# Closing stage of the decoder step: earlier transposes back to token order, and the final normalisation split into two row groups

A Trainium2 kernel in raw Bass, reviewed for correctness before it was run.

## The reference

~~~python
import math
import jax, jax.numpy as jnp
from jax import lax
import numpy as np
D_MODEL = 2048
BATCH = 1
SEQ = 512
DEPTH = 1
DEC_BATCH = 8
DEC_SEQ = 8
PAST_LEN = 512
PAGE_SIZE = 128
N_ATT_HEADS = 8
ATT_HEAD_DIM = 128
ATT_WIDTH = N_ATT_HEADS * ATT_HEAD_DIM
N_IDX_HEADS = 16
IDX_DIM = 64
TOPK_MAX = 256
N_SSM_HEADS = 16
SSM_HEAD_DIM = 64
SSM_WIDTH = N_SSM_HEADS * SSM_HEAD_DIM
N_SSM_GROUPS = 2
SSM_STATE = 128
CONV_W = 4
CONV_DIM = SSM_WIDTH + 2 * N_SSM_GROUPS * SSM_STATE
SSD_CHUNK = 128
MIX_WIDTH = ATT_WIDTH + SSM_WIDTH
IN_WIDTH = 3 * ATT_WIDTH + N_IDX_HEADS * IDX_DIM + IDX_DIM + N_IDX_HEADS + SSM_WIDTH + CONV_DIM + N_SSM_HEADS
FFN_HIDDEN = -(-8 * D_MODEL // (3 * 256)) * 256
N_BUCKETS = 32
MAX_DISTANCE = 128
NORM_EPS = 1e-6
PROMPT_QBLOCK = 64
SAMPLE_QBLOCK = 1
kernel_name = "hymba_dsa_ssd_decoder_step"
def _split_points():
    sizes = [ATT_WIDTH, ATT_WIDTH, ATT_WIDTH, N_IDX_HEADS * IDX_DIM, IDX_DIM, N_IDX_HEADS,
             SSM_WIDTH, CONV_DIM, N_SSM_HEADS]
    return [int(s) for s in np.cumsum(sizes)[:-1]]
def rmsnorm(x, g):
    xf = x.astype(jnp.float32)
    y = xf * lax.rsqrt(jnp.mean(xf * xf, axis=-1, keepdims=True) + NORM_EPS)
    return (y * g.astype(jnp.float32)).astype(x.dtype)
def t5_bucket(rel):
    max_exact = N_BUCKETS // 2
    relf = jnp.maximum(rel, 1).astype(jnp.float32)
    large = max_exact + (jnp.log(relf / max_exact) / math.log(MAX_DISTANCE / max_exact)
                         * (N_BUCKETS - max_exact)).astype(jnp.int32)
    large = jnp.minimum(large, N_BUCKETS - 1)
    return jnp.where(rel < max_exact, rel, large)
def indexer_topk(qi, w, kidx, qpos, topk):
    s = jax.nn.relu(jnp.einsum('bqhd,bld->bqhl', qi, kidx))
    score = jnp.einsum('bqhl,bqh->bql', s, w).astype(jnp.float32)
    allowed = jnp.arange(kidx.shape[1], dtype=jnp.int32)[None, :] <= qpos[:, None]
    score = jnp.where(allowed[None], score, -jnp.inf)
    _, idx = lax.top_k(score, topk)
    return idx
def sparse_attend(q, k_sel, v_sel, idx, qpos, rel_bias):
    logits = jnp.einsum('bqhd,bqkhd->bqhk', q, k_sel).astype(jnp.float32) * (ATT_HEAD_DIM ** -0.5)
    rel = qpos[None, :, None] - idx
    bias = rel_bias[t5_bucket(jnp.maximum(rel, 0))]
    logits = logits + jnp.moveaxis(bias, -1, 2).astype(jnp.float32)
    logits = jnp.where((rel >= 0)[:, :, None, :], logits, -jnp.inf)
    p = jax.nn.softmax(logits, axis=-1)
    return jnp.einsum('bqhk,bqkhd->bqhd', p.astype(v_sel.dtype), v_sel)
def _gather_rows(a, i):
    return jax.vmap(lambda ab, ib: ab[ib])(a, i)
def dsa_prompt(q, k, v, qi, w, kidx, rel_bias):
    B, S = q.shape[:2]
    topk = min(TOPK_MAX, S // 4)
    nb = S // PROMPT_QBLOCK
    def blk(xs):
        qb, qib, wb, qpos = xs
        idx = indexer_topk(qib, wb, kidx, qpos, topk)
        return sparse_attend(qb, _gather_rows(k, idx), _gather_rows(v, idx), idx, qpos, rel_bias)
    to_blocks = lambda a: jnp.moveaxis(a.reshape(B, nb, PROMPT_QBLOCK, *a.shape[2:]), 1, 0)
    qpos = jnp.arange(S, dtype=jnp.int32).reshape(nb, PROMPT_QBLOCK)
    out = lax.map(blk, (to_blocks(q), to_blocks(qi), to_blocks(w), qpos))
    return jnp.moveaxis(out, 0, 1).reshape(B, S, ATT_WIDTH)
def dsa_sample(q, k_new, v_new, qi, w, kidx_new, cache_k, cache_v, cache_kidx, page_table, rel_bias):
    B, T = q.shape[:2]
    n_pages = page_table.shape[1]
    past = n_pages * PAGE_SIZE
    kidx_past = cache_kidx[page_table].reshape(B, past, IDX_DIM)
    kidx_all = jnp.concatenate([kidx_past, kidx_new], axis=1)
    topk = min(TOPK_MAX, (past + T) // 4)
    def gather(cache, new, idx):
        in_past = idx < past
        pidx = jnp.minimum(idx, past - 1)
        phys = jnp.take_along_axis(page_table, (pidx // PAGE_SIZE).reshape(B, -1), axis=1).reshape(idx.shape)
        rows_past = cache[phys, pidx % PAGE_SIZE]
        rows_new = _gather_rows(new, jnp.clip(idx - past, 0, T - 1))
        return jnp.where(in_past[..., None, None], rows_past, rows_new)
    nb = T // SAMPLE_QBLOCK
    def blk(xs):
        qb, qib, wb, qpos = xs
        idx = indexer_topk(qib, wb, kidx_all, qpos, topk)
        return sparse_attend(qb, gather(cache_k, k_new, idx), gather(cache_v, v_new, idx), idx, qpos, rel_bias)
    to_blocks = lambda a: jnp.moveaxis(a.reshape(B, nb, SAMPLE_QBLOCK, *a.shape[2:]), 1, 0)
    qpos = (past + jnp.arange(T, dtype=jnp.int32)).reshape(nb, SAMPLE_QBLOCK)
    out = lax.map(blk, (to_blocks(q), to_blocks(qi), to_blocks(w), qpos))
    return jnp.moveaxis(out, 0, 1).reshape(B, T, ATT_WIDTH)
def causal_conv(xbc, conv_w, conv_b, prefix):
    T = xbc.shape[1]
    xp = jnp.concatenate([prefix.astype(xbc.dtype), xbc], axis=1)
    out = conv_b + sum(xp[:, j:j + T] * conv_w[j] for j in range(CONV_W))
    return jax.nn.silu(out), xp[:, -(CONV_W - 1):]
def ssd_scan(x, dt, A, Bm, Cm, h0, chunk):
    Bsz, T = x.shape[:2]
    nc = T // chunk
    rep = N_SSM_HEADS // N_SSM_GROUPS
    f32 = jnp.float32
    Bh = jnp.repeat(Bm.astype(f32), rep, axis=2)
    Ch = jnp.repeat(Cm.astype(f32), rep, axis=2)
    a = dt * A
    to_chunks = lambda t: jnp.moveaxis(t.reshape(Bsz, nc, chunk, *t.shape[2:]), 1, 0)
    causal = jnp.tril(jnp.ones((chunk, chunk), dtype=bool))
    def step(h, xs):
        xc, dtc, ac, Bc, Cc = xs
        acum = jnp.cumsum(ac, axis=1)
        seg = acum[:, :, None, :] - acum[:, None, :, :]
        decay = jnp.exp(jnp.where(causal[None, :, :, None], seg, -jnp.inf))
        cb = jnp.einsum('bihn,bjhn->bijh', Cc, Bc)
        y_intra = jnp.einsum('bijh,bjh,bjhp->bihp', cb * decay, dtc, xc)
        y_inter = jnp.einsum('bihn,bhpn->bihp', Cc, h) * jnp.exp(acum)[..., None]
        last = acum[:, -1]
        wts = jnp.exp(last[:, None, :] - acum) * dtc
        h_new = h * jnp.exp(last)[..., None, None] + jnp.einsum('bjh,bjhn,bjhp->bhpn', wts, Bc, xc)
        return h_new, y_intra + y_inter
    h_fin, ys = lax.scan(step, h0.astype(f32),
                         (to_chunks(x.astype(f32)), to_chunks(dt), to_chunks(a), to_chunks(Bh), to_chunks(Ch)))
    y = jnp.moveaxis(ys, 0, 1).reshape(Bsz, T, N_SSM_HEADS, SSM_HEAD_DIM)
    return y, h_fin
def layer(x, att_fn, conv_prefix, h0, chunk, norm_attn, w_in, idx_k_norm, conv_w, conv_b,
          dt_bias, a_log, d_skip, ssm_norm, w_out, norm_ffn, w_gate, w_up, w_down):
    B, T, _ = x.shape
    u = rmsnorm(x, norm_attn)
    proj = u @ w_in
    q, k, v, qi, ki, wi, z, xbc, dtr = jnp.split(proj, _split_points(), axis=-1)
    q = q.reshape(B, T, N_ATT_HEADS, ATT_HEAD_DIM)
    k = k.reshape(B, T, N_ATT_HEADS, ATT_HEAD_DIM)
    v = v.reshape(B, T, N_ATT_HEADS, ATT_HEAD_DIM)
    qi = qi.reshape(B, T, N_IDX_HEADS, IDX_DIM)
    ki = rmsnorm(ki, idx_k_norm)
    att = att_fn(q, k, v, qi, wi, ki)
    xc, conv_tail = causal_conv(xbc, conv_w, conv_b, conv_prefix)
    xs = xc[..., :SSM_WIDTH].reshape(B, T, N_SSM_HEADS, SSM_HEAD_DIM)
    Bm = xc[..., SSM_WIDTH:SSM_WIDTH + N_SSM_GROUPS * SSM_STATE].reshape(B, T, N_SSM_GROUPS, SSM_STATE)
    Cm = xc[..., SSM_WIDTH + N_SSM_GROUPS * SSM_STATE:].reshape(B, T, N_SSM_GROUPS, SSM_STATE)
    dt = jax.nn.softplus(dtr.astype(jnp.float32) + dt_bias.astype(jnp.float32))
    A = -jnp.exp(a_log.astype(jnp.float32))
    y, h_fin = ssd_scan(xs, dt, A, Bm, Cm, h0, chunk)
    y = (y + d_skip.astype(jnp.float32)[:, None] * xs.astype(jnp.float32)).astype(x.dtype)
    y = rmsnorm(y.reshape(B, T, SSM_WIDTH) * jax.nn.silu(z), ssm_norm)
    h = x + jnp.concatenate([att, y], axis=-1) @ w_out
    f = rmsnorm(h, norm_ffn)
    h = h + (jax.nn.silu(f @ w_gate) * (f @ w_up)) @ w_down
    return h, k, v, ki, conv_tail, h_fin.astype(h0.dtype)
def setup_inputs(seed: int = 0) -> dict:
    key = jax.random.key(seed)
    ks = jax.random.split(key, 24)
    f32 = jnp.float32
    n_pages = PAST_LEN // PAGE_SIZE
    used = DEC_BATCH * n_pages
    n_phys = used + max(1, used // 4)
    nrm = lambda k, shape, s: s * jax.random.normal(k, shape, f32)
    dt0 = jnp.exp(jax.random.uniform(ks[14], (DEPTH, N_SSM_HEADS), f32, math.log(1e-3), math.log(1e-1)))
    return {
        "x_prompt": nrm(ks[0], (BATCH, SEQ, D_MODEL), 1.0),
        "x_sample": nrm(ks[1], (DEC_BATCH, DEC_SEQ, D_MODEL), 1.0),
        "cache_k": nrm(ks[2], (DEPTH, n_phys, PAGE_SIZE, N_ATT_HEADS, ATT_HEAD_DIM), 1.0),
        "cache_v": nrm(ks[3], (DEPTH, n_phys, PAGE_SIZE, N_ATT_HEADS, ATT_HEAD_DIM), 1.0),
        "cache_kidx": nrm(ks[4], (DEPTH, n_phys, PAGE_SIZE, IDX_DIM), 1.0),
        "state_conv": nrm(ks[5], (DEPTH, DEC_BATCH, CONV_W - 1, CONV_DIM), 1.0),
        "state_ssm": nrm(ks[6], (DEPTH, DEC_BATCH, N_SSM_HEADS, SSM_HEAD_DIM, SSM_STATE), 0.1),
        "page_table": jax.random.permutation(ks[7], n_phys)[:used].reshape(DEC_BATCH, n_pages).astype(jnp.int32),
        "rel_bias": nrm(ks[8], (N_BUCKETS, N_ATT_HEADS), 0.5),
        "norm_attn": 1.0 + nrm(ks[9], (DEPTH, D_MODEL), 0.02),
        "w_in": nrm(ks[10], (DEPTH, D_MODEL, IN_WIDTH), D_MODEL ** -0.5),
        "idx_k_norm": 1.0 + nrm(ks[11], (DEPTH, IDX_DIM), 0.02),
        "conv_w": nrm(ks[12], (DEPTH, CONV_W, CONV_DIM), CONV_W ** -0.5),
        "conv_b": nrm(ks[13], (DEPTH, CONV_DIM), 0.02),
        "dt_bias": dt0 + jnp.log(-jnp.expm1(-dt0)),
        "a_log": jnp.log(jax.random.uniform(ks[15], (DEPTH, N_SSM_HEADS), f32, 1.0, 16.0)),
        "d_skip": 1.0 + nrm(ks[16], (DEPTH, N_SSM_HEADS), 0.1),
        "ssm_norm": 1.0 + nrm(ks[17], (DEPTH, SSM_WIDTH), 0.02),
        "w_out": nrm(ks[18], (DEPTH, MIX_WIDTH, D_MODEL), MIX_WIDTH ** -0.5),
        "norm_ffn": 1.0 + nrm(ks[19], (DEPTH, D_MODEL), 0.02),
        "w_gate": nrm(ks[20], (DEPTH, D_MODEL, FFN_HIDDEN), D_MODEL ** -0.5),
        "w_up": nrm(ks[21], (DEPTH, D_MODEL, FFN_HIDDEN), D_MODEL ** -0.5),
        "w_down": nrm(ks[22], (DEPTH, FFN_HIDDEN, D_MODEL), FFN_HIDDEN ** -0.5),
        "norm_final": 1.0 + nrm(ks[23], (D_MODEL,), 0.02),
    }
def reference(x_prompt, x_sample, cache_k, cache_v, cache_kidx, state_conv, state_ssm, page_table,
              rel_bias, norm_attn, w_in, idx_k_norm, conv_w, conv_b, dt_bias, a_log, d_skip, ssm_norm,
              w_out, norm_ffn, w_gate, w_up, w_down, norm_final):
    hp, hs = x_prompt, x_sample
    kp, vp, kip, cp, sp = [], [], [], [], []
    ksm, vsm, kism, csm, ssm_s = [], [], [], [], []
    zero_conv = jnp.zeros((x_prompt.shape[0], CONV_W - 1, CONV_DIM), x_prompt.dtype)
    zero_ssm = jnp.zeros((x_prompt.shape[0], N_SSM_HEADS, SSM_HEAD_DIM, SSM_STATE), state_ssm.dtype)
    for l in range(DEPTH):
        wl = (norm_attn[l], w_in[l], idx_k_norm[l], conv_w[l], conv_b[l], dt_bias[l], a_log[l],
              d_skip[l], ssm_norm[l], w_out[l], norm_ffn[l], w_gate[l], w_up[l], w_down[l])
        att_p = lambda q, k, v, qi, wi, ki: dsa_prompt(q, k, v, qi, wi, ki, rel_bias)
        hp, k1, v1, ki1, c1, s1 = layer(hp, att_p, zero_conv, zero_ssm, SSD_CHUNK, *wl)
        ck, cv, cki = cache_k[l], cache_v[l], cache_kidx[l]
        att_s = lambda q, k, v, qi, wi, ki: dsa_sample(q, k, v, qi, wi, ki, ck, cv, cki, page_table, rel_bias)
        hs, k2, v2, ki2, c2, s2 = layer(hs, att_s, state_conv[l], state_ssm[l], hs.shape[1], *wl)
        kp.append(k1); vp.append(v1); kip.append(ki1); cp.append(c1); sp.append(s1)
        ksm.append(k2); vsm.append(v2); kism.append(ki2); csm.append(c2); ssm_s.append(s2)
    y_prompt = rmsnorm(hp, norm_final)
    y_sample = rmsnorm(hs, norm_final)
    return (y_prompt, y_sample,
            jnp.stack(kp), jnp.stack(vp), jnp.stack(kip), jnp.stack(cp), jnp.stack(sp),
            jnp.stack(ksm), jnp.stack(vsm), jnp.stack(kism), jnp.stack(csm), jnp.stack(ssm_s))
_drawn_inputs = setup_inputs
def setup_inputs(seed=0):
    import zlib
    import numpy as np
    out = dict(_drawn_inputs(seed))
    spreads = {}
    factors = {'idx_k_norm': 7.59,
     'ssm_norm': 4.72,
     'norm_ffn': 4.594,
     'norm_final': 8.25,
     'rel_bias': 3.072}
    for name, (base, spread) in spreads.items():
        noise = np.random.default_rng([zlib.crc32(name.encode()), seed]).standard_normal(out[name].shape)
        drawn = base * np.exp(spread * noise) if base else spread * noise
        out[name] = __import__('jax').numpy.asarray(drawn.astype(out[name].dtype))
    for name, factor in factors.items():
        out[name] = (out[name] * factor).astype(out[name].dtype)
    return out
~~~

## The kernel before

This version passed the check below.

Parts that the change does not touch are left out, as marked.

~~~python
import math
import numpy as np
import concourse.bass as bass
from concourse import mybir
from contextlib import ExitStack
F32 = mybir.dt.float32
F32R = mybir.dt.float32r
I32 = mybir.dt.int32
ALU = mybir.AluOpType
ACT = mybir.ActivationFunctionType
AX = mybir.AxisListType
P = 128
DM = 2048
KT = DM // P
NP, NB, NQ = 512, 8, 8
NS = NB * NQ
NT = NP + NS
HALF = NT // 2
NH, DH = 8, 128
NI, DI = 16, 64
NM, DS = 16, 64
CONV = 1536
QKV, QI0, KI0, Z0, XB0, DT0 = 1024, 3072, 4096, 4176, 5200, 6736
HID = 5632
NG = HID // 512
PAST, PAGE = 512, 128
TOPK_P, TOPK_S = 128, 130
MASKED = -3.0e38
BIG = 1.0e30
REL = 384
SCALE = DH ** -0.5
EPS = 1e-6
def build(nc, I, O):
    ctx = ExitStack()
    with ctx:
# ... lines 36 to 46 left out
        def sem(name):
            return ctx.enter_context(nc.semaphore(name))
        def scratch(name, shape):
            return nc.dram_tensor(name, shape, F32).ap()
        AH = sb("AH", [P, KT, NT], F32R)
        AL = sb("AL", [P, KT, NT], F32R)
        WRAW = sb("WRAW", [P, 4, KT * P])
        WH = sb("WH", [P, 2, 8, P], F32R)
        WL = sb("WL", [P, 2, 8, P], F32R)
# ... lines 56 to 66 left out
        PT_OFF = [0, 128, 384, 768]
        XR = sb("XR", [P, KT, NT], at=side)
# ... lines 69 to 165 left out
        SET = 2 * 8 * HALF * 4
# ... lines 167 to 184 left out
        H = [sb(f"H{i}", [P, 2, 4, NT], F32R, at=low + 3 * i * SET) for i in range(2)]
        XD = sb("XD", [P, KT, NT], at=low + SET)
# ... lines 187 to 195 left out
        PS = ctx.enter_context(nc.psum_tensor("PS", [P, 8, 512], F32))
        G = [PS[:, 2 * i:2 * i + 2, :] for i in range(2)]
        B = [PS[:, 4 + i, :] for i in range(4)]
        F = [PS[:, 3 * i:3 * i + 3, :] for i in range(2)]
# ... lines 200 to 306 left out
        def wait(eng, name):
            b, n = use[name]
            eng.wait_ge(full[b], n + 1)
        def given(eng, name):
            b, n = use[name]
            eng.wait_ge(free[b], n + 1)
# ... lines 313 to 315 left out
        TF = T3 + KT
        CD = C3 + 2 * KT
        NPAIR = HID // P
        NALL = NPAIR + 16
        NPROD = 7 * NALL
        LOOP0 = 12
        G0, NL = 8, NG - 8
        TL, CL = TF + 16 * (NL - 1), CD + 8 * (NL - 1)
        FIRST = (NPAIR, NPAIR + 8)
        seq = [(q, j) for q in range(NALL) for j in range(7)]
        seq[0:7] = [(0, j) for j in (0, 3, 1, 2, 4, 5, 6)]
        POS = {v: c for c, v in enumerate(seq)}
        ADD = {v: n + 1 for n, v in enumerate(v for v in seq if v[1] in (1, 4, 5, 6))}
        KEEP = {v: n + 1 for n, v in enumerate(v for v in seq if v[1] in (0, 2, 3))}
        RAW = {}
# ... lines 331 to 335 left out
        D_AT = {1: 0, 2: 1}
        LOADS = 16 * 7
        ATT_FIRST = (0, 2, 1, 3)
        NCONST = 13
        OPERANDS = ("x00", "x10", "t2", "t1", "t3", "x11", "t4")
        op_in, OP_BASE = x_in + kc_in[0:2], (16,) * 5 + (128,) * 2
        PAIR_COL = [QI0 + 256 * p for p in range(4)] + [Z0 + 256 * p for p in range(4)] + [XB0 + 256 * p for p in range(6)]
        w_v = I["w_in"].rearrange("(k p) n -> p k n", p=P)
        def y_tok(t):
            return y_out[:, t, :] if t < 4 else y_outs[:, :]
        @block.sync
        def _(sp):
            def const(dst, src, slow=False):
                sp.dma_start(dst, src, allow_slow_non_contiguous=slow).then_inc(s["c_in"], 16)
            for t in range(4):
# ... lines 351 to 446 left out
            def load_mamba(i):
                one = lambda ap: ap.then_inc(s["ssm_in"], 16)
                rows = lambda t, n: bass.AP(t.tensor, n * (P * NT), [[NT, P], [1, NT]])
                sp.dma_start(xs[:, :], rows(xcS, i)).then_inc(s["xs_in"], 16)
# ... lines 451 to 472 left out
            def load_v(a, b, rows):
                for j in range(4):
                    sp.dma_start(vca[:, b, j, :], I["cache_v"][bass.ds(rows[j], PAGE), bass.ds(a * DH, DH)]).then_inc(s["vca_in"], 16)
            def load_mix(n, lo, hi):
                sp.dma_start(mx[:, lo:hi, :], mixS[lo:hi].rearrange("k p n -> p k n")).then_inc(mx_in[n], 16)
            def load_kx(b):
                sp.wait_ge(kca_in[b % 2], 256 * 7 + 64 * (b // 2))
# ... lines 480 to 635 left out
            for q in range(2, NPAIR):
                load_weights(q)
                if q % 2:
                    store_hidden(q // 2 - 1)
            for e, q in enumerate(FIRST):
                load_weights(q)
                if e == 0:
# ... lines 643 to 674 left out
            sp.wait_ge(xr_st[0], 16 * 16)
            sp.dma_start(XD[:, 12:14, :], xrS[12:14].rearrange("k p n -> p k n")).then_inc(xd_in[3], 16)
            slot_free(NALL - 1)
            to_slot(1, down_rows(G0, 1))
            sp.wait_ge(s["p_done"], NPROD)
            load_hidden(G0 + 1, 1)
            store_sums(NALL - 1)
            sp.wait_ge(xr_st[1], 16 * 16)
            sp.dma_start(XD[:, 14:16, :], xrS[14:16].rearrange("k p n -> p k n")).then_inc(xd_in[3], 16)
            sp.dma_start(gfin[:, :], I["norm_final"].partition_broadcast(P)).then_inc(s["gf_in"], 16)
            sp.wait_ge(s["w_lo"], CD + 4)
            to_slot(0, down_rows(G0 + 1, 0))
            sp.wait_ge(s["w_lo"], CD + 8)
            to_slot(1, down_rows(G0 + 1, 1))
            for g in range(2, NL):
                sp.wait_ge(s["hl_done"], 4 * g - 4)
                load_hidden(G0 + g, g % 2)
                for d in range(2):
                    sp.wait_ge(s["w_lo"], CD + 8 * g + 4 * d - 4)
                    to_slot(d, down_rows(G0 + g, d))
            sp.wait_ge(s["tail_out"], 32)
            for n, t in enumerate((0, 2, 1, 3, 4)):
                sp.wait_ge(s["ya_scaled" if t in (2, 3) else "y_scaled"], (1, 2, 1, 2, 3)[t])
                src = y_tok(t)
                sp.dma_start(O["y_prompt"][t * P:(t + 1) * P, :] if t < 4 else O["y_sample"], src).then_inc(s["y_out"], 16)
            sp.wait_ge(s["y_out"], 80)
        def upper(act, c, raw, half, w=P):
            if not (isinstance(c, int) and c < 2):
                act.wait_ge(s["w_used"], c - 1)
            nc.scalar.copy(WH[:, half, :, 0:w], raw[:, 8 * half:8 * half + 8, :]).then_inc(s["w_hi"], 1)
        def lower(pool, c, raw, half, w=P):
            pool.wait_ge(s["w_hi"], c + 1)
            nc.gpsimd.tensor_tensor(WL[:, half, :, 0:w], raw[:, 8 * half:8 * half + 8, :], WH[:, half, :, 0:w].bitcast(F32), ALU.subtract).then_inc(s["w_lo"], 1)
        def w_down_half(pslot, h):
            return WRAW[:, 2 * pslot:2 * pslot + 2, :].rearrange("p s c -> p (s c)").rearrange("p (k c) -> p k c", c=1024)[:, :, 256 * h:256 * h + 256]
        def as_down(w, half):
            return w[:, half, :, :].rearrange("p (k t) c -> p k (t c)", t=2)
        def upper_p(act, c, h, f, down, slot=None):
            if slot == 3:
                nc.scalar.copy(W3[:, 0, :, :], raw_pair((1, 0)[f % 2], h // 2)[:, 8 * (h % 2):8 * (h % 2) + 8, :]).then_inc(s["w_hi"], 1)
                return
            act.wait_ge(s["w_used"], c - 1)
            if slot is not None:
                nc.scalar.copy(WH[:, slot, :, :], raw_pair((1, 0)[f % 2], h // 2)[:, 8 * (h % 2):8 * (h % 2) + 8, :]).then_inc(s["w_hi"], 1)
# ... lines 719 to 755 left out
        BANK = (0, 1, 0, 2, 0, 2, 0)
        @block.gpsimd
        def _(pool):
# ... lines 759 to 768 left out
            for h in range(4):
                lower_p(pool, C3 + h, ATT_FIRST[h], 0, False, (0, 1, 3, 1)[h])
            for h in range(4):
                lower_p(pool, C3 + 4 + h, h, 1, False)
# ... lines 773 to 795 left out
        def _(pe):
# ... lines 797 to 807 left out
            for h in range(2):
                half_unit(pe, h, h, 0, 112, ready=lambda k: pe.wait_ge(s["a_lo"], k + 1))
            def inverse_rms():
                pe.wait_ge(s["init"], 3)
# ... lines 812 to 1186 left out
            def mamba_step(d, k):
# ... lines 1188 to 1190 left out
                for wt, act in ((wh, AH), (wh, AL), (wl, AH)):
                    for h in range(2):
                        last = mm(G[(T3 + d) % 2][:, h, 0:HALF], wt[:, k - 8, :], act[:, k, h * HALF:(h + 1) * HALF], start=False, stop=(k == KT - 1 and wt is wl))
                if k == KT - 1:
                    last.then_inc(s["w_used"], 1)
# ... lines 1196 to 1218 left out
            def seventh(c, q, j, r, up):
# ... lines 1220 to 1231 left out
                last.then_inc(s["p_done"], 1)
            for c, (q, j) in enumerate(seq):
                if c == 0:
                    pe.wait_ge(s["tile_taken"], T3 + KT)
# ... lines 1236 to 1238 left out
                    norm_sum()
                if q in FIRST:
                    pe.wait_ge(s["x_lo"], 7 * FIRST.index(q) + 7 + j + 1)
                seventh(c, q, j, c % 3, q % 2)
            def group_pe(g, b, after=None):
                pe.wait_ge(s["hl_done"], 4 * g + 4)
                for h in range(8):
                    down_half(8 * g + (CD + h), h % 2, 16 * g + (TF + 2 * h), 2 * h, H[b])
                    if after:
                        after(h)
            group_pe(0, 0)
            group_pe(NL - 2, 1)
            def back(m):
                pe.wait_ge(s["tile_taken"], TL + 4 * m + 4)
                for t in range(5):
                    name = ("y", m, t)
                    rows = P if t < 4 else NS
                    claim(pe, name)
                    for j in range(4):
                        last = tr(bank(name)[0:rows, j * P:(j + 1) * P], XD[:, 4 * m + j, t * P:t * P + rows], ident[:, :])
                    made(last, name)
            group_pe(NL - 1, 0, lambda h: back((h - 3) // 2) if h in (3, 5, 7) else None)
            back(3)
        @block.scalar
        def _(act):
            copy, actv = nc.scalar.copy, nc.scalar.activation
            act.dma_start(ident[:, :], I["ident"]).then_inc(s["id_in"], 16)
            act.dma_start(WRAW[:, 0, 0:KT * 112], I["w_side"]).then_inc(w_in[0], 32)
            act.dma_start(g_attn[:, :], I["norm_attn"]).then_inc(s["g_in"], 16)
            def token_squares(t):
                rows = P if t < 4 else NS
                act.wait_ge(x_in[t], 16)
                if t:
                    act.wait_ge(s["ssx_done"], t)
                actv(WRAW[0:rows, 1, :], xin[0:rows, t, :], ACT.Square, accum_out=ssx[0:rows, t:t + 1]).then_inc(s["ssx_done"], 1)
            for n in range(0, 20, 2):
                t, c = n // 4, n % 4
                rows = P if t < 4 else NS
                wait(act, ("x", n))
                ins = copy(XR[:, 4 * c:4 * c + 4, t * P:t * P + rows], bank(("x", n))[:, 0:4 * rows].rearrange("p (a b) -> p a b", a=4))
                taken(ins, ("x", n))
                if n == 10:
                    act.wait_ge(w_in[0], 32)
# ... lines 1282 to 1284 left out
            for k in range(KT):
                if k % 4 == 0:
                    act.wait_ge(free[k // 4], 5)
                actv(AH[:, k, :], XR[:, k, :], ACT.Copy, scale=g_attn[:, k:k + 1]).then_inc(s["a_hi"], 1)
            def hi(c):
                p, j, h = (c + 2) // 4, (c - 2) % 4 // 2, c % 2
                if (c - 2) % 4 == 0:
                    act.wait_ge(w_in[p % 2], 16 * (p // 2 + 2) if p % 2 == 0 else 16 * (p // 2 + 1))
                upper(act, c, raw_pair(p % 2, j), h)
            token_squares(0)
            hi(2)
            for t in range(1, 4):
                token_squares(t)
            hi(3)
            token_squares(4)
            act.wait_ge(s["init"], 3)
            act.wait_ge(s["ssx_done"], 5)
            actv(ssx[:, 5:9], ssx[:, 0:4], ACT.Sqrt, bias=eps[:, :], scale=1.0 / DM).then_inc(s["ssx_rt"], 1)
            actv(ssx[0:NS, 9:10], ssx[0:NS, 4:5], ACT.Sqrt, bias=eps[0:NS, :], scale=1.0 / DM).then_inc(s["ssx_rt"], 1)
            hi(4)
            flat = rstd[:, :, :].rearrange("p a b -> p (a b)")
            wait(act, "ss0")
# ... lines 1307 to 1309 left out
            for c in range(5, 8):
                hi(c)
            wait(act, "bd")
            ins = copy(bdt[:, :], bank("bd")[0:NH, 0:REL])
# ... lines 1314 to 1324 left out
            act.wait_ge(s["ki_ms"], 1)
            actv(small[:, 8:13], small[:, 0:5], ACT.Sqrt, bias=eps[:, :], scale=1.0 / DI).then_inc(s["ki_rt"], 1)
            act.wait_ge(s["c_in"], 16 * NCONST)
            actv(dvec[:, 2:3], dvec[:, 1:2], ACT.Exp).then_inc(s["dt_a"], 1)
            hi(8)
            act.wait_ge(s["dt_b"], 1)
            actv(dtmp[:, 2, :], dtmp[:, 1, :], ACT.Exp).then_inc(s["dt_a"], 1)
            act.wait_ge(s["dt_b"], 2)
            actv(dtmp[:, 3, :], dtmp[:, 3, :], ACT.Ln).then_inc(s["dt_a"], 1)
            hi(9)
            act.wait_ge(s["dt_b"], 3)
            actv(da[:, 2, :], da[:, 2, :], ACT.Exp).then_inc(s["dt_a"], 1)
# ... lines 1337 to 1387 left out
            def first_tap(m):
# ... lines 1389 to 1393 left out
                actv(flat[:, 0:NP], cb[:, j, 0:NP], ACT.Identity, scale=convw[:, m, 0:1], bias=convw[:, m, 4:5])
                actv(flat[:, NP:NT].rearrange("p (b t) -> p b t", b=NB), cs[:, j, :, 0:NQ], ACT.Identity, scale=convw[:, m, 0:1], bias=convw[:, m, 4:5]).then_inc(s["tap0"], 1)
            def conv_silu(m):
                act.wait_ge(s["cv_done"], m + 1)
# ... lines 1398 to 1433 left out
            def exp_logits(i, t):
                a = i - 1
                act.wait_ge(s["nmax"], 5 * a + t + 1)
                v = lgs[:, :] if t == 4 else lg[:, PT_OFF[t]:PT_OFF[t] + (t + 1) * P]
                actv(v, v, ACT.Exp, bias=stat[:, 0, t:t + 1], accum_out=stat[:, 1, t:t + 1]).then_inc(s["expd"], 1)
            def exp_decay(i, n):
                act.wait_ge(s["seg"], 10 * i + (n - 9))
# ... lines 1441 to 1469 left out
            def turn_act(i, att=True, units=True, mamba=True, nxt=True):
# ... lines 1471 to 1550 left out
                if not units:
                    actv(stat[:, 2, 7:8], eps[:, 0:1], ACT.Sqrt)
                probs(1)
                outputs(0)
# ... lines 1555 to 1565 left out
                outputs(2)
                if not units:
                    act.wait_ge(s["ssy_done"], 1)
                    for h in range(2):
                        actv(rstd[:, h, :], G[(T3 + 1) % 2][:, h, 0:HALF], ACT.Sqrt, bias=eps[:, :], scale=1.0 / (NM * DS)).then_inc(s["ssy_taken"], 1)
                    hi_p(C3 + 1, 2, 0, 1)
                outputs(3)
                tgiven(act, "fin", i)
                act.dma_start(bass.AP(O["ssm_prompt"].tensor, a * (P * P), [[P, P], [1, P]]), fin).then_inc(s["finout"], 16)
                act.wait_ge(s["y_done"], i)
                act.dma_start(bass.AP(mixS.tensor, a * (P * NT) + 8 * P * NT, [[NT, P], [1, NT]]), xs[:, :]).then_inc(s["ymix"], 16)
                evac(i, "ats", attT[:, NP:NT].rearrange("p (m c q) -> p m c q", m=2, c=4),
                     bank("ats")[:, 0:P].rearrange("p (c m q) -> p m c q", c=4, m=4)[:, 0:2, :, :])
                tgiven(act, "ats", i)
                act.dma_start(bass.AP(mixS.tensor, a * (P * NT), [[NT, P], [1, NT]]), attT[:, :]).then_inc(s["mixa"], 16)
            turn_act(0, att=False, mamba=False)
            turn_act(1)
            for i in range(2, 7):
                turn_act(i)
            turn_act(7, nxt=False)
            turn_act(8, units=False)
            def token_sums(m):
                for t in range(5):
                    n, rows = 5 * m + t, P if t < 4 else NS
                    wait(act, ("y", m, t))
                    if n >= 2:
                        act.wait_ge(s["y_sq"], n - 1)
                    actv(sqy[0:rows, n % 2, :], bank(("y", m, t))[0:rows, :], ACT.Square, accum_out=ssy[0:rows, t, m:m + 1]).then_inc(s["y_sq"], 1)
            mix_high(7)
            act.wait_ge(s["lg_done"], 5 * 7 + 5)
            hi_p(C3 + 2, ATT_FIRST[2], 0, 3)
            mix_high(8)
            hi_p(C3 + 3, ATT_FIRST[3], 0, 1)
            for j in range(9, KT):
                mix_high(j)
            def squares(n):
                act.wait_ge(s["tile_taken"], T3 + n + 1)
                if n >= 2:
                    act.wait_ge(s["ssf_used"], n - 1)
                actv(sqf[:, n % 2, :], xt[:, n % 2, :], ACT.Square).then_inc(s["sqf_done"], 1)
                act.dma_start(xrS[n], xt[:, n % 2, :]).then_inc(xr_st[n % 2], 16)
            def weigh_x(n):
                act.wait_ge(s["tile_taken"], T3 + n + 1)
                actv(XR[:, n, :], xt[:, n % 2, :], ACT.Copy, scale=gains[:, n:n + 1]).then_inc(s["x_g"], 1)
            def x_high(name, src):
                copy(xo[name][:, 0, :, :], src).then_inc(s["x_hi"], 1)
# ... lines 1612 to 1672 left out
            for h in range(2):
                wait(act, f"ssf{h}")
                taken(actv(rstd[:, h, :], bank(f"ssf{h}")[:, 0:HALF], ACT.Sqrt, bias=eps[:, :], scale=1.0 / DM), f"ssf{h}")
            def turn_high(e, n):
                j = n + 4
# ... lines 1678 to 1680 left out
            for c in range(5, NPROD):
                window(c)
                if c % 14 == 9 and c // 14 < NPAIR // 2:
                    gates(c // 14)
                for e, q in enumerate(FIRST):
                    turn_high(e, c - 7 * q)
            def upper_d(g, h):
# ... lines 1688 to 1693 left out
            def high_hidden(g, b, j):
                if j == 0:
                    act.wait_ge(hr_in[b], 8 * (g - b) + 16)
                    if isinstance(g, int) and g < 2:
                        act.wait_ge(s["p_done"], NPROD - 5 if g == 0 else NPROD)
                    else:
                        act.wait_ge(s["w_used"], 8 * g + (CD - 8))
                copy(H[b][:, 0, j, :], hraw[b][:, j, :]).then_inc(s["hh_done"], 1)
            def group_act(g, b, more=True, after=None):
                for h in range(8):
                    upper_d(g, h)
                    if more and 2 <= h < 6:
                        high_hidden(g + 1, 1 - b, h - 2)
                    if after:
                        after(h)
            for j in range(4):
                high_hidden(0, 0, j)
            group_act(0, 0)
            group_act(NL - 2, 1)
            def finish_sums(h):
                if h == 1:
                    act.wait_ge(s["rt_done"], 1)
                    actv(rfin[:, 10:11], rfin[:, 11:12], ACT.Sqrt, bias=eps[:, :]).then_inc(s["rt_done"], 1)
                if h in (5, 7):
                    token_sums((h - 5) // 2)
            group_act(NL - 1, 0, False, finish_sums)
            token_sums(2)
            token_sums(3)
            act.wait_ge(s["ssy_sum"], 1)
            actv(rfin[:, 5:10], rfin[:, 0:5], ACT.Sqrt, bias=eps[:, :], scale=1.0 / DM).then_inc(s["rt_done"], 1)
            act.wait_ge(s["rfin_done"], 1)
            for t in (2, 3):
                for m in range(4):
                    given(act, ("y", m, t))
                actv(y_tok(t), y_tok(t), ACT.Copy, scale=rfin[:, t:t + 1]).then_inc(s["ya_scaled"], 1)
        @block.vector
        def _(dve):
            ts_, tt, stt, cp = nc.vector.tensor_scalar, nc.vector.tensor_tensor, nc.vector.scalar_tensor_tensor, nc.vector.tensor_copy
            chained = [0]
            def link(ins):
                chained[0] += 1
                ins.then_inc(s["chain"], 1)
                dve.wait_ge(s["chain"], chained[0])
            nc.vector.memset(ones[:, :], 1.0).then_inc(s["init"], 1)
            nc.vector.memset(eps[:, :], EPS).then_inc(s["init"], 1)
            nc.vector.memset(tokd[:, :, :, :], 0.0).then_inc(s["init"], 1)
            for n in range(1, 20, 2):
                t, c = n // 4, n % 4
                rows = P if t < 4 else NS
                wait(dve, ("x", n))
                taken(cp(XR[:, 4 * c:4 * c + 4, t * P:t * P + rows], bank(("x", n))[:, 0:4 * rows].rearrange("p (a b) -> p a b", a=4)), ("x", n))
            for k in range(KT):
                if k % 4 == 0:
                    dve.wait_ge(free[k // 4], 5)
                dve.wait_ge(s["a_hi"], k + 1)
                stt(AL[:, k, :], XR[:, k, :], g_attn[:, k:k + 1], AH[:, k, :].bitcast(F32), ALU.mult, ALU.subtract).then_inc(s["a_lo"], 1)
            dve.wait_ge(s["ssx_rt"], 2)
            nc.vector.reciprocal(ssx[:, 0:4], ssx[:, 5:9]).then_inc(s["ssx_inv"], 1)
            nc.vector.reciprocal(ssx[0:NS, 4:5], ssx[0:NS, 9:10]).then_inc(s["ssx_inv"], 1)
            dve.wait_ge(s["id_in"], 16)
            dve.wait_ge(s["ssx_inv"], 2)
            tt(diag[:, 0:4, :], ident[:, :].rearrange("p (t n) -> p t n", t=1).to_broadcast([P, 4, P]),
               ssx[:, 0:4].rearrange("p (t n) -> p t n", n=1).to_broadcast([P, 4, P]), ALU.mult).then_inc(s["diag_done"], 1)
            ts_(diag[0:NS, 4, 0:NS], ident[0:NS, 0:NS], ssx[0:NS, 4:5], None, ALU.mult).then_inc(s["diag_done"], 1)
            dve.wait_ge(s["x_store"], 16)
            nc.vector.memset(kwt[:, :, :], 0.0).then_inc(s["init"], 1)
            for h in range(2):
                given(dve, f"ss{h}")
            dve.wait_ge(s["w_used"], 2)
            ins = tt(kwd[:, :].rearrange("p (a b) -> p a b", a=2), G[0][0:112, :, 0:HALF], rstd[0:112, :, :], ALU.mult)
# ... lines 1764 to 1768 left out
            take_qi(0)
            given(dve, "kw0")
            given(dve, "kw1")
            link(nc.vector.memset(small[:, 0:8], 0.0))
            link(tt(kin[:, :, 0, :], kwt[:, :, 0:DI], kwt[:, :, 0:DI], ALU.mult))
            nc.vector.reduce_sum(small[:, 0:5], kin[:, :, 0, :], AX.X).then_inc(s["ki_ms"], 1)
            link(cp(wtok[:, :, :], kwt[:, :, 64:80]))
            dve.wait_ge(s["ki_rt"], 1)
            link(nc.vector.reciprocal(small[:, 0:5], small[:, 8:13]))
            link(tt(kin[:, :, 1, :], kwt[:, :, 0:DI], small[:, 0:5].rearrange("p (a b) -> p a b", b=1).to_broadcast([P, 5, DI]), ALU.mult))
            link(tt(kin[:, :, 0, :], kin[:, :, 1, :], gk[:, :].rearrange("p (a b) -> p a b", a=1).to_broadcast([P, 5, DI]), ALU.mult))
# ... lines 1780 to 1782 left out
            dve.wait_ge(s["dt_a"], 1)
            link(ts_(dvec[:, 3:4], dvec[:, 2:3], -1.0, None, ALU.mult))
            link(ts_(dtmp[:, 0, :], dtmp[:, 0, :], dvec[:, 0:1], None, ALU.add))
            stt(dtmp[:, 1, :], dtmp[:, 0, :], -1.0, dtmp[:, 0, :], ALU.mult, ALU.min).then_inc(s["dt_b"], 1)
            take_qi(1)
            dve.wait_ge(s["dt_a"], 2)
            ts_(dtmp[:, 3, :], dtmp[:, 2, :], 1.0, None, ALU.add).then_inc(s["dt_b"], 1)
            dve.wait_ge(s["dt_b"], 2)
            link(ts_(da[:, 1, :], dtmp[:, 2, :], 1.0, None, ALU.add))
            link(nc.vector.reciprocal(da[:, 0, :], da[:, 1, :]))
            link(stt(da[:, 1, :], da[:, 1, :], 1.0, dtmp[:, 2, :], ALU.subtract, ALU.subtract))
            link(tt(da[:, 1, :], da[:, 1, :], da[:, 0, :], ALU.mult))
            dve.wait_ge(s["dt_a"], 3)
            link(tt(dtmp[:, 3, :], dtmp[:, 3, :], da[:, 1, :], ALU.subtract))
            link(stt(da[:, 0, :], dtmp[:, 0, :], 0.0, dtmp[:, 3, :], ALU.max, ALU.add))
            link(ts_(dtmp[:, 0, :], da[:, 0, :], dvec[:, 3:4], None, ALU.mult))
            link(nc.vector.memset(dtmp[:, 1, :], 1.0))
            link(nc.vector.memset(dtmp[:, 1, 0:NP].rearrange("p (c j) -> p c j", j=P)[:, :, 0:1], 0.0))
            link(nc.vector.memset(dtmp[:, 1, NP:NT].rearrange("p (c j) -> p c j", j=NQ)[:, :, 0:1], 0.0))
            link(nc.vector.tensor_tensor_scan(da[:, 1, :], dtmp[:, 1, :], dtmp[:, 0, :], 0.0, ALU.mult, ALU.add))
            for lo, hi, n in ((0, NP, P), (NP, NT, NQ)):
                v = da[:, 1, lo:hi].rearrange("p (c j) -> p c j", j=n)
                last = tt(da[:, 2, lo:hi].rearrange("p (c j) -> p c j", j=n), v[:, :, n - 1:n].to_broadcast([NM, (hi - lo) // n, n]), v, ALU.subtract)
# ... lines 1806 to 1830 left out
            OFF = {1: 0, 2: 256, 3: 640}
            used = 0
            for z in range(8):
                for t in (1, 2, 3):
                    for e in range(2):
# ... lines 1836 to 1843 left out
                        else:
                            ts_(dst, src, wtok[:, t, h:h + 1], None, ALU.mult).then_inc(s["rl_used"], 1)
                        n += 1
                dve.wait_ge(s["w_used"], 2 * z + 20)
# ... lines 1848 to 1897 left out
            m8 = small[:, 16:24]
            def pick_largest(r, lo, hi, finish=False):
                if r < 3:
                    t, rows, w = r + 1, P, (r + 2) * P
# ... lines 1902 to 1910 left out
                if finish:
# ... lines 1912 to 1919 left out
                    link(tt(g_, g_, c_, ALU.add))
                    ts_(dst, g_, 1.0, BIG, ALU.subtract, ALU.mult).then_inc(s["topk"], 1)
                    dve.wait_ge(s["topk"], r + 1)
            given(dve, ("sct", 2))
# ... lines 1924 to 1963 left out
            def logits(i, t):
# ... lines 1965 to 1973 left out
                dve.wait_ge(s["lg_done"], 5 * a + t + 1)
                nc.vector.reduce_max(stat[:, 0, t:t + 1], v, AX.X, negate=True).then_inc(s["nmax"], 1)
            def normal(i, t):
                a = i - 1
                v = lgs[:, :] if t == 4 else lg[:, PT_OFF[t]:PT_OFF[t] + (t + 1) * P]
                dve.wait_ge(s["expd"], 5 * a + t + 1)
                la(nc.vector.reciprocal(stat[:, 2, t:t + 1], stat[:, 1, t:t + 1]))
                ts_(v, v, stat[:, 2, t:t + 1], None, ALU.mult).then_inc(s["prob"], 1)
            def seg(i, n):
                c, e = n // 2, n % 2
                rows = P if c < 4 else NS
                ts_(ex[0:rows, e, 0:rows], abc[0:rows, e, c * P:c * P + rows], colb[0:rows, c, 1, e:e + 1], 0.0, ALU.subtract, ALU.min).then_inc(s["seg"], 1)
            def weigh(i, n):
                c, e = n // 2, n % 2
# ... lines 1988 to 2003 left out
            def turn_dve(i, att=True, units=True, mamba=True):
# ... lines 2005 to 2076 left out
                dve.wait_ge(s["lg_done"], 5 * a + 5)
                nc.vector.reduce_max(stat[:, 0, 4:5], lgs[:, :], AX.X, negate=True).then_inc(s["nmax"], 1)
                take_y(i, 3)
                normal(i, 4)
# ... lines 2081 to 2111 left out
                if not units:
                    nc.vector.reciprocal(rstd[:, 1, :], rstd[:, 1, :]).then_inc(s["ry_done"], 1)
                la.end()
            turn_dve(0, att=False, mamba=False)
# ... lines 2116 to 2248 left out
            for t in range(2):
                dve.wait_ge(xr_st[t], 16 * (KT // 2))
            prepare(4, 0, 4, 1, 0, lambda: x_low("t3", x_part(0, 1), 5))
            prepare(5, 0, 5, 2, 0, lambda: x_low("x11", x_part(1, 1), 6))
            x_low("t4", x_part(1, 0), 7)
            dve.wait_ge(s["x_lo"], 7)
# ... lines 2255 to 2272 left out
            for c in range(5, NPROD):
                q1, j1 = seq[c - 1]
                if c + 2 < NPROD:
                    q2, j2 = seq[c + 2]
                    prepare(c + 2, q2, j2, (c + 2) % 3, q2 % 2, lambda: gather(q1, j1, q1 % 2))
                    if j2 == 5 and q2 % 2 == 0 and 0 < q2 <= 32:
                        sums(q2 // 2 - 1)
                    if c in (6, 7):
                        given(dve, f"ssf{c - 6}")
                        nc.vector.reciprocal(rstd[:, c - 6, :], rstd[:, c - 6, :]).then_inc(s["ry_done"], 1)
                    if q2 % 2 and q2 < NPAIR and j2 in (3, 4, 5):
                        for t in ((0,), (1,), (0, 1))[j2 - 3]:
                            scale_gate(q2 // 2, t, j2 == 5)
                else:
# ... lines 2287 to 2289 left out
                    gather(q1, j1, q1 % 2)
                for e, q in enumerate(FIRST):
                    turn_low(e, c - 7 * q)
            gather(NALL - 1, 6, 1)
            dve.wait_ge(xr_st[0], 16 * 16)
            nc.vector.memset(ssy[:, :, :], 1.0)
            nc.vector.memset(rfin[:, :], 1.0).then_inc(s["rt_done"], 1)
            def take_down(g, n):
                if n % 2:
                    dve.wait_ge(s["w_used"], 8 * g + (CD + n // 2 + 1))
                else:
                    dve.wait_ge(s["d_tile"], 8 * g + (n // 2 + 1))
                if isinstance(g, int) and g == 0 and n % 4 == 0:
                    dve.wait_ge(xd_in[n // 4], 32 if n == 12 else 16)
                tt(two(XD[:, n, :]), G[n % 2][:, :, 0:HALF], two(XD[:, n, :]), ALU.add).then_inc(s["tile_taken"], 1)
            def group_dve(g, b, more=True, after=None):
                for n in range(KT):
                    take_down(g, n)
                    if more and 6 <= n < 10:
                        low_hidden(g + 1, 1 - b, n - 6)
                    if after:
                        after(n)
            def take_back(m, t):
                name = ("y", m, t)
                rows = P if t < 4 else NS
                dve.wait_ge(s["y_sq"], 5 * m + t + 1)
                taken(tt(y_tok(t)[:, 512 * m:512 * m + 512], bank(name)[0:rows, :], gfin[0:rows, 512 * m:512 * m + 512], ALU.mult), name)
            group_dve(0, 0)
            group_dve(NL - 2, 1)
            def finish_rows(n):
                if n == 7:
                    dve.wait_ge(s["gf_in"], 16)
                if n in (7, 11, 15):
                    for t in range(5):
                        take_back(n // 4 - 1, t)
            group_dve(NL - 1, 0, False, finish_rows)
            for t in range(5):
                take_back(3, t)
            dve.wait_ge(s["y_sq"], 20)
            nc.vector.reduce_sum(rfin[:, 0:5], ssy[:, :, :], AX.X).then_inc(s["ssy_sum"], 1)
            dve.wait_ge(s["rt_done"], 3)
            nc.vector.reciprocal(rfin[:, 0:5], rfin[:, 5:10]).then_inc(s["rfin_done"], 1)
            dve.wait_ge(s["rfin_done"], 1)
            for t in (0, 1, 4):
                rows = P if t < 4 else NS
                for m in range(4):
                    given(dve, ("y", m, t))
                ts_(y_tok(t), y_tok(t), rfin[0:rows, t:t + 1], None, ALU.mult).then_inc(s["y_scaled"], 1)
def bucket(rel):
    rel = max(rel, 0)
    if rel < 16:
        return rel
    return min(16 + int(math.log(rel / 16) / math.log(8) * 16), 31)
def kernel(**inputs):
    import concourse.bacc as _bacc
    from concourse.bass_utils import run_bass_kernel_spmd as _run
    f = np.float32
    nc = _bacc.Bacc("TRN2", target_bir_lowering=False, num_devices=1)
    a = dict(inputs)
    arrays = {"x_prompt": a["x_prompt"][0], "x_sample": a["x_sample"].reshape(NS, DM), "w_in": a["w_in"][0],
              "w_side": np.concatenate([a["w_in"][0][:, KI0:KI0 + 96], a["w_in"][0][:, DT0:DT0 + 16]], axis=1).reshape(KT, P, 112).transpose(1, 0, 2).reshape(P, KT * 112),
              "conv": np.concatenate([a["conv_w"][0].reshape(4, 12, P), a["conv_b"][0].reshape(1, 12, P)]).transpose(2, 1, 0),
              "norm_attn": a["norm_attn"][0].reshape(KT, P).T, "idx_k_norm": a["idx_k_norm"][0],
              "cache_kidx": a["cache_kidx"][0].reshape(-1, DI), "state_conv": a["state_conv"][0].reshape(24, CONV),
              "page_table": a["page_table"].reshape(-1), "rel_bias": a["rel_bias"],
              "dt_bias": a["dt_bias"][0], "a_log": a["a_log"][0], "d_skip": a["d_skip"][0], "ssm_norm": a["ssm_norm"][0].reshape(8, P).T, "norm_ffn": a["norm_ffn"][0].reshape(KT, P).T, "norm_final": a["norm_final"],
              "w_out": a["w_out"][0], "w_gate": a["w_gate"][0], "w_up": a["w_up"][0], "w_down": a["w_down"][0],
              "cache_k": a["cache_k"][0].reshape(-1, QKV), "cache_v": a["cache_v"][0].reshape(-1, QKV), "state_ssm": a["state_ssm"][0].reshape(-1, P)}
    onehot = np.zeros((32, REL), f)
# ... lines 2359 to 2379 left out
    I = {k[3:]: nc.dram_tensor(k, v.shape, mybir.dt.from_np(v.dtype), kind="ExternalInput").ap() for k, v in arrays.items()}
    outs = {"y_prompt": (NP, DM), "y_sample": (NS, DM), "kidx_prompt": (NP, DI), "kidx_sample": (NS, DI), "conv_prompt": (3, CONV), "conv_sample": (24, CONV),
            "k_prompt": (NP, QKV), "v_prompt": (NP, QKV), "k_sample": (NS, QKV), "v_sample": (NS, QKV),
            "ssm_prompt": (NM * DS, P), "ssm_sample": (NB * NM * DS, P)}
    O = {k: nc.dram_tensor(k, v, F32, kind="ExternalOutput").ap() for k, v in outs.items()}
    build(nc, I, O)
    r = _run(nc, [arrays], core_ids=[0]).results[0]
    shapes = (("y_prompt", (1, NP, DM)), ("y_sample", (NB, NQ, DM)), ("k_prompt", (1, 1, NP, NH, DH)), ("v_prompt", (1, 1, NP, NH, DH)),
              ("kidx_prompt", (1, 1, NP, DI)), ("conv_prompt", (1, 1, 3, CONV)), ("ssm_prompt", (1, 1, NM, DS, P)),
              ("k_sample", (1, NB, NQ, NH, DH)), ("v_sample", (1, NB, NQ, NH, DH)), ("kidx_sample", (1, NB, NQ, DI)),
# ... lines 2390 to 2392 left out
~~~

## The change

The change shortens the serial tail after the last down-projection group. Each of the first three sets of four finished tiles is transposed back one half-unit earlier, and the square sums of the first two on the scalar engine and the gain multiplies of all three on the vector engine move with it. The final normalisation is done in two batches, token blocks 0–1 and then 2–4, so that the first rows are scaled and stored while the last blocks are still being summed. Scaling is shared out anew: the scalar engine takes blocks 1 and 3, the vector engine takes 0, 2 and 4, and the output DMAs follow the order of completion.

~~~diff
--- before.py
+++ after.py
@@ -692,10 +692,10 @@
                 for d in range(2):
                     sp.wait_ge(s["w_lo"], CD + 8 * g + 4 * d - 4)
                     to_slot(d, down_rows(G0 + g, d))
             sp.wait_ge(s["tail_out"], 32)
-            for n, t in enumerate((0, 2, 1, 3, 4)):
-                sp.wait_ge(s["ya_scaled" if t in (2, 3) else "y_scaled"], (1, 2, 1, 2, 3)[t])
+            for n, t in enumerate((0, 1, 2, 4, 3)):
+                sp.wait_ge(s["ya_scaled" if t in (1, 3) else "y_scaled"], (1, 1, 2, 2, 3)[t])
                 src = y_tok(t)
                 sp.dma_start(O["y_prompt"][t * P:(t + 1) * P, :] if t < 4 else O["y_sample"], src).then_inc(s["y_out"], 16)
             sp.wait_ge(s["y_out"], 80)
         def upper(act, c, raw, half, w=P):
@@ -1256,9 +1256,9 @@
                     claim(pe, name)
                     for j in range(4):
                         last = tr(bank(name)[0:rows, j * P:(j + 1) * P], XD[:, 4 * m + j, t * P:t * P + rows], ident[:, :])
                     made(last, name)
-            group_pe(NL - 1, 0, lambda h: back((h - 3) // 2) if h in (3, 5, 7) else None)
+            group_pe(NL - 1, 0, lambda h: back((h - 2) // 2) if h in (2, 4, 6) else None)
             back(3)
         @block.scalar
         def _(act):
             copy, actv = nc.scalar.copy, nc.scalar.activation
@@ -1583,10 +1583,10 @@
             for i in range(2, 7):
                 turn_act(i)
             turn_act(7, nxt=False)
             turn_act(8, units=False)
-            def token_sums(m):
-                for t in range(5):
+            def token_sums(m, ts=range(5)):
+                for t in ts:
                     n, rows = 5 * m + t, P if t < 4 else NS
                     wait(act, ("y", m, t))
                     if n >= 2:
                         act.wait_ge(s["y_sq"], n - 1)
@@ -1713,20 +1713,24 @@
             def finish_sums(h):
                 if h == 1:
                     act.wait_ge(s["rt_done"], 1)
                     actv(rfin[:, 10:11], rfin[:, 11:12], ACT.Sqrt, bias=eps[:, :]).then_inc(s["rt_done"], 1)
-                if h in (5, 7):
-                    token_sums((h - 5) // 2)
-            group_act(NL - 1, 0, False, finish_sums)
-            token_sums(2)
-            token_sums(3)
-            act.wait_ge(s["ssy_sum"], 1)
-            actv(rfin[:, 5:10], rfin[:, 0:5], ACT.Sqrt, bias=eps[:, :], scale=1.0 / DM).then_inc(s["rt_done"], 1)
-            act.wait_ge(s["rfin_done"], 1)
-            for t in (2, 3):
+                if h in (4, 6):
+                    token_sums((h - 4) // 2)
+            def scale_rows(t):
+                act.wait_ge(s["rfin_done"], 1 if t < 2 else 2)
                 for m in range(4):
                     given(act, ("y", m, t))
                 actv(y_tok(t), y_tok(t), ACT.Copy, scale=rfin[:, t:t + 1]).then_inc(s["ya_scaled"], 1)
+            group_act(NL - 1, 0, False, finish_sums)
+            token_sums(2)
+            for n, (ts, lo, hi) in enumerate((((0, 1, 2), 0, 2), ((3, 4), 2, 5))):
+                token_sums(3, ts)
+                if n:
+                    scale_rows(1)
+                act.wait_ge(s["ssy_sum"], n + 1)
+                actv(rfin[:, 5 + lo:5 + hi], rfin[:, lo:hi], ACT.Sqrt, bias=eps[:, :], scale=1.0 / DM).then_inc(s["rt_done"], 1)
+            scale_rows(3)
         @block.vector
         def _(dve):
             ts_, tt, stt, cp = nc.vector.tensor_scalar, nc.vector.tensor_tensor, nc.vector.scalar_tensor_tensor, nc.vector.tensor_copy
             chained = [0]
@@ -2316,26 +2320,35 @@
                 taken(tt(y_tok(t)[:, 512 * m:512 * m + 512], bank(name)[0:rows, :], gfin[0:rows, 512 * m:512 * m + 512], ALU.mult), name)
             group_dve(0, 0)
             group_dve(NL - 2, 1)
             def finish_rows(n):
-                if n == 7:
+                if n == 5:
                     dve.wait_ge(s["gf_in"], 16)
-                if n in (7, 11, 15):
+                if n in (5, 9, 13):
                     for t in range(5):
                         take_back(n // 4 - 1, t)
+            def row_sums(lo, hi):
+                dve.wait_ge(s["y_sq"], 15 + hi)
+                nc.vector.reduce_sum(rfin[:, lo:hi], ssy[:, lo:hi, :], AX.X).then_inc(s["ssy_sum"], 1)
+            def row_scales(n, lo, hi, own_ts):
+                dve.wait_ge(s["rt_done"], n + 3)
+                nc.vector.reciprocal(rfin[:, lo:hi], rfin[:, 5 + lo:5 + hi]).then_inc(s["rfin_done"], 1)
+                dve.wait_ge(s["rfin_done"], n + 1)
+                for t in own_ts:
+                    rows = P if t < 4 else NS
+                    for m in range(4):
+                        given(dve, ("y", m, t))
+                    ts_(y_tok(t), y_tok(t), rfin[0:rows, t:t + 1], None, ALU.mult).then_inc(s["y_scaled"], 1)
             group_dve(NL - 1, 0, False, finish_rows)
-            for t in range(5):
-                take_back(3, t)
-            dve.wait_ge(s["y_sq"], 20)
-            nc.vector.reduce_sum(rfin[:, 0:5], ssy[:, :, :], AX.X).then_inc(s["ssy_sum"], 1)
-            dve.wait_ge(s["rt_done"], 3)
-            nc.vector.reciprocal(rfin[:, 0:5], rfin[:, 5:10]).then_inc(s["rfin_done"], 1)
-            dve.wait_ge(s["rfin_done"], 1)
-            for t in (0, 1, 4):
-                rows = P if t < 4 else NS
-                for m in range(4):
-                    given(dve, ("y", m, t))
-                ts_(y_tok(t), y_tok(t), rfin[0:rows, t:t + 1], None, ALU.mult).then_inc(s["y_scaled"], 1)
+            take_back(3, 0)
+            take_back(3, 1)
+            row_sums(0, 2)
+            take_back(3, 2)
+            row_scales(0, 0, 2, (0,))
+            take_back(3, 3)
+            take_back(3, 4)
+            row_sums(2, 5)
+            row_scales(1, 2, 5, (2, 4))
 def bucket(rel):
     rel = max(rel, 0)
     if rel < 16:
         return rel
~~~

## The check

The check is the build for the chip, then a run in the instruction-level simulator with its race detector on. The run must end, and the outputs must be finite and agree with the reference within bounds. The ways it can end:

A. it passes
B. a data race: two accesses to the same memory (SBUF, PSUM or DRAM) that nothing orders, a PSUM bank conflict among them
C. a semaphore race: a wait that different increments can meet, or an increment or clear that is not ordered with a wait and can change what the wait sees
D. deadlock or hang: instructions wait on each other for ever, whether the build finds the cycle, the simulator stops, or the run times out
E. NaN or inf turns up in an output or on the way
F. wrong values: finite, but they differ from the reference by more than the check allows
G. a read of memory that was never written or still holds another tile's data, or an access out of bounds
H. the build refuses the kernel: no space, an operand or instruction that the hardware rules do not allow, or a check of the builder such as low-precision accumulation
I. the chip stops the program with an error

## The review, before the run

**Cross-engine order in the last group (deadlock).** The new PE order is h0 h1 h2 back0 h3 h4 back1 h5 h6 back2 h7 back3. `back(m)` waits for `TL + 4 * m + 4`, that is tiles 0..4m+3. By then half-units 0..2m+2 are issued, which cover tiles up to 4m+5.
- The vector engine takes tiles up to 5, 9 and 13 before `take_back(0)`, `take_back(1)` and `take_back(2)`. Those tiles come from h2, h4 and h6, each issued before the matching `back`. `n // 4 - 1` gives 0, 1, 2.
- The scalar engine runs `token_sums(0)` after upper 4. By the `c - 1` rule seen in `upper` and `upper_p`, upper 4 needs only h2 used. `token_sums(1)` follows upper 6, which needs h4, and `token_sums(2)` follows upper 7, which needs h5.
- h3 needs upper 3, h5 needs upper 5 and h7 needs upper 7. `back0` can complete before upper 5, and `back1` before upper 7.
- Five names over about four banks means the fifth claim waits for the first `take_back`. That is reachable in every round. No cycle was found.

**XD.** `back(m)` reads tiles 4m..4m+3 after they are taken. The vector engine then adds into tiles 4m+4 and above, which are disjoint.

**Semaphore counts.**
- `rt_done`: memset 1, warm-up Sqrt 2, the two Sqrts 3 and 4. The waits are `n + 3`, so 3 and 4.
- `y_sq`: block (3,1) is count 17 and (3,4) is count 20. `15 + hi` gives 17 and 20.
- `ssy_sum` and `rfin_done` each reach 2, with waits for 1 then 2.
- `y_scaled` follows blocks 0, 2, 4 as 1, 2, 3, and `ya_scaled` follows 1, 3 as 1, 2. The sync tuple `(1, 1, 2, 2, 3)[t]` matches, and five stores make 80.

**Final two-batch handshake.** The scalar engine finishes `token_sums(3, (0, 1, 2))`, then waits for `ssy_sum` 1, which needs only `y_sq` 17. The vector engine's `take_back(3, 2)` needs 18, already given. `row_scales(0, ...)` needs `rt_done` 3, which the scalar engine issues before blocks 3–4. `scale_rows(1)` needs `rfin_done` 1, which does not depend on blocks 3–4. This closes without a loop.

**rfin and ssy hazards.** Batch one uses columns 0:2 and 5:7; batch two uses 2:5 and 7:10. The reciprocal overwrites sums only after `rt_done` shows that Sqrt has read them. `rfin_done` is waited for before scaling, on the same engine too. The sums of blocks 0–1 read `ssy[:, 0:2, :]` while the scalar engine may write `ssy[:, 2, 3]`; the bytes are disjoint. The memset to 1.0 still covers the unused rows of block 4.

**y_tok.** `given` for all four m precedes each in-place scale, on whichever engine now owns the block. Stores wait for that scale.

**PSUM.** The vector read of a y bank follows the scalar read through `y_sq`, and PE reuse follows `taken`. The order of y names is unchanged, so the bank numbering still holds.

**Python.** The loop variable `hi` rebinds the helper `hi(c)` in the scalar block, but nothing calls that helper afterwards. Slices and shapes are legal.

**Numerics.** The arithmetic per row is the same.

**Least trusted place.** The addresses of `y_out`, `y_outs` and `sqy` are in omitted lines. Their first writes move from after h3 to after h2. If one lay over the second half of `WRAW`, the lowering of h3 could still be reading it. The old code already wrote column 0:512 of every `y_out` block while the first half of `WRAW` was live, which argues against an overlap with that half only. Retired operand sets, three beyond the four that H and XD span, would hold about 55 KB per partition, and these buffers with `gfin` need about 53 KB. `gfin` is guarded by `gf_in`, moved to `n == 5`.

Chances: A 80%, B 9%, C 3%, D 4%, E 1%, F 1%, G 1%, H 1%, I 0%.

Forecast: A

## The result

The version passed the check. It also gave the right result on a Trainium2 chip.

## An earlier try

An earlier version of this change deadlocked:

~~~text
DeadlockException: Deadlock detected!
simulate(): machine quiescent with 21 timeline(s) still parked — deadlock:
  core 0 I-24075: parked on DeviceAcquire { device: Engine { engine: PE, component: WAIT_STAGE }, role: OTHER, parts: DeviceParts { mask: 65535, mode: 0 } }
  core 0 I-24075: parked on SemWait { wait: SyncWait { sync_type: semaphore, id: 251, ant_name: Some("free0"), wait_mode: sem_ge_imm, wait_value: Some(147), wait_reg: None }, receive_overhead_ns: 29 }
  core 0 I-24076: parked on DeviceAcquire { device: Engine { engine: PE, component: WAIT_STAGE }, role: OTHER, parts: DeviceParts { mask: 65535, mode: 0 } }
  core 0 I-24077: parked on DeviceAcquire { device: Engine { engine: PE, component: WAIT_STAGE }, role: OTHER, parts: DeviceParts { mask: 65535, mode: 0 } }
  core 0 I-24078: parked on DeviceAcquire { device: Engine { engine: PE, component: WAIT_STAGE }, role: OTHER, parts: DeviceParts { mask: 65535, mode: 0 } }
  core 0 I-24080: parked on DeviceAcquire { device: Engine { engine: PE, component: WAIT_STAGE }, role: OTHER, parts: DeviceParts { mask: 65535, mode: 0 } }
[cut]
~~~

From that version to this one:

~~~diff
--- before.py
+++ after.py
@@ -2315,21 +2315,21 @@
                         after(n)
             def take_back(m, t):
                 name = ("y", m, t)
                 rows = P if t < 4 else NS
                 dve.wait_ge(s["y_sq"], 5 * m + t + 1)
                 taken(tt(y_tok(t)[:, 512 * m:512 * m + 512], bank(name)[0:rows, :], gfin[0:rows, 512 * m:512 * m + 512], ALU.mult), name)
             group_dve(0, 0)
             group_dve(NL - 2, 1)
             def finish_rows(n):
-                if n == 7:
+                if n == 5:
                     dve.wait_ge(s["gf_in"], 16)
-                if n in (6, 10, 14):
+                if n in (5, 9, 13):
                     for t in range(5):
                         take_back(n // 4 - 1, t)
             def row_sums(lo, hi):
                 dve.wait_ge(s["y_sq"], 15 + hi)
                 nc.vector.reduce_sum(rfin[:, lo:hi], ssy[:, lo:hi, :], AX.X).then_inc(s["ssy_sum"], 1)
             def row_scales(n, lo, hi, own_ts):
                 dve.wait_ge(s["rt_done"], n + 3)
                 nc.vector.reciprocal(rfin[:, lo:hi], rfin[:, 5 + lo:5 + hi]).then_inc(s["rfin_done"], 1)
                 dve.wait_ge(s["rfin_done"], n + 1)
~~~

## Which parts matter

Each of these was run through the same check:

- the change without its part at lines 696 to 697 (from `for n, t in enumerate((0, 2, 1, 3, 4)):`) of the kernel before: failed with a data race ("RaceCondition: Single-core race (core 0) / WRITE(y_out_187) without proper synchronization with prior op READ(y_out_187) that updates y_out to 32, but this WRITE only waited on y_out >= 0. The prior op is SDMA packets on HWDGE queue of SP (qSPDynamicHW) engines 0,1,2,3,4,5,6,7,8,9,10,11,12,13,14,15 (#973 on engine 0). / Prior Instruction I-3457 :  SP DMACopy wait:S[ya_scaled]>=1 out=[dt.float32@y_prompt_set+524288:[[2048, 128], [1, 2048]]] in=[dt.float32@y_out_187_set+4096:[[8192, 128], [1, 2048]]] queue=qSPDynamicHW mode=Copy oob_is_err=True cce_op=AluO")
- the change without its part at lines 2320 to 2337 (from `if n == 7:`) of the kernel before: deadlocked ("DeadlockException: Deadlock detected! / simulate(): machine quiescent with 16 timeline(s) still parked — deadlock: /   core 0 I-24075: parked on DeviceAcquire { device: Engine { engine: PE, component: WAIT_STAGE }, role: OTHER, parts: DeviceParts { mask: 65535, mode: 0 } }")

## Why

The new tail rests on two orders: the one that lets PE finish each `back(m)`, and the one that ties each store to the engine that scales its block.

**Interleave of transposes and tiles.** On PE the last group runs h0, h1, h2, back(0), h3, h4, back(1), h5, h6, back(2), h7, back(3). `group_pe` passes `2 * h` as the first tile of half-unit h, so h2 yields tiles 4 and 5, and h3 yields tiles 6 and 7. `back(m)` needs tiles 0 to 4m+3 (`TL + 4 * m + 4`) and claims five names. If a claim reuses a bank, it must wait for a `take_back`, which sits at the hook of the vector engine.

The hook therefore has a window. It must come at or after tile 4m+3, since `take_back(m)` depends on `back(m)`. It must come no later than tile 4m+5, the last tile of the half-unit issued before `back(m)`. The shipped values 5, 9 and 13 are the last legal ones.

**The earlier try.** Its hook was `if n in (6, 10, 14):`, one tile too late. In code order, PE has the claims of back(0) ahead of h3. The vector engine has `take_down` of tile 6 ahead of `take_back(0, ...)`. The vector engine waits for h3, while PE, ahead of h3, waits for a bank that only `take_back(0, ...)` gives up. The log shows PE parked on `free0`. Releases of the G tiles go through `tile_taken`, so a `free` semaphore points to a claimed bank. The bodies of `claim` and the bank map are left out, so the exact name is not counted here.

The run without lines 2320 to 2337 keeps the old hook at 7, 11 and 15 and also deadlocks, with PE instruction I-24075 parked as before. Tile 7 is h3's second tile, so the same circle follows. That run also keeps the old single sum behind all five `take_back(3, t)`: `take_back(3, 3)` waits for `y_sq` 19, while the scalar engine stops at 18 to wait for `ssy_sum` 1. This would be a second stop on its own, but that cause was not run apart.

**The wait for `gfin`.** The same fix moved `n == 7` to `n == 5`. At hook 6, the first `take_back` would have read `gfin` before `gf_in` was waited for at n = 7. That lay behind the deadlock and was not run separately.

**The scalar hook.** `token_sums(0)` moved from h = 5 to h = 4. By the `c - 1` wait visible in `upper_p`, upper 5 needs h3 used. Staying at 5 should close the same kind of circle through `y_sq`. The waits of `upper_d` are left out, and this was not run.

**Stores.** Blocks 1 and 2 changed owner. With the old sync lines, the store of block 2 waits for `ya_scaled` 1, which now means block 1 is scaled. The race report shows this: destination offset 524288 = 2 * 128 * 2048, `wait:S[ya_scaled]>=1`, and a later write to the same buffer waiting on `y_out >= 0`. Now `(1, 1, 2, 2, 3)[t]` gives y_scaled 1, 2, 3 to blocks 0, 2, 4 and ya_scaled 1, 2 to blocks 1, 3.

**Two-batch sums.** `15 + hi` gives 17 and 20. `n + 3` gives 3 and 4 after the memset and the warm-up Sqrt. Batch one, columns 0:2 and 5:7, is disjoint from batch two, columns 2:5 and 7:10. The scalar engine issues the first Sqrt before it starts blocks 3 and 4 of m = 3.

**Not settled.** The addresses of `y_out`, `y_outs` and `sqy` are left out. That their earlier writes are safe rests on the clean run with the race detector on and the right result on the chip, not on the printed code.

## On a chip

Nothing is open on correctness for the run made: the version also gave the right result on a Trainium2 chip. The check counts a PSUM bank conflict as a race, and the Trainium skill's PSUM page says that the chip neither arbitrates nor stalls on one; here the vector read of a y bank follows the scalar read through `y_sq`.

## The review in hindsight

The forecast of a pass was right. The deciding step was the pairing "Those tiles come from h2, h4 and h6, each issued before the matching `back`", which is exactly the condition that the earlier try broke with hooks at 6, 10 and 14. The counts of `y_sq`, `rt_done`, `ssy_sum`, `rfin_done`, `y_scaled` and `ya_scaled` were worked out with numbers and held.

One real weakness is that the review did not say how narrow the margin is. It found 5, 9 and 13 reachable but did not note that they are the last legal tiles and that one more closes a circle. Its largest doubt, 9% on a race, went to storage overlap in omitted lines, while the deadlock, the way a near version actually failed, got 4%. The count "about four banks" agrees with the printed list `B`, but the map from y names to banks is in lines that are left out.

## What to carry to other kernels

When a consumer stage is moved earlier on one engine, compute for every other engine in its loop the last hook position that still precedes work issued behind the stage. Here tile 5 passed and tile 6 deadlocked. When work is dealt out anew between engines, recheck each downstream wait by which block a count now stands for: an unchanged `ya_scaled >= 1` was still met, but for another block, and the store raced. A wait guarding a constant, such as `gf_in`, must stay ahead of its first reader when that reader moves, unless another wait ahead of the reader already shows the load complete.
